# A change to a kernel

A Trainium2 kernel in raw Bass. Each change is traced through the code before it is run; then its result is given, and at the end why.

## The inputs

From the reference program:

~~~python
D_MODEL = 1024
BATCH = 1
SEQ = 128
DEPTH = 2
DEC_BATCH = 1
DEC_SEQ = 512
PAST_LEN = 128
GRID_W = 64
ML_HEADS = 4
ML_HEAD_DIM = 128
ML_WIDTH = ML_HEADS * ML_HEAD_DIM
ML_CHUNK = 64
CV_WIDTH = 512
CV_TAPS = 3
NA_HEADS = 8
NA_HEAD_DIM = 64
NA_WIDTH = NA_HEADS * NA_HEAD_DIM
NA_WIN_ROWS = 8
NA_WIN_COLS = 16
NA_QBLOCK = 16
NA_KBAND = 32
N_BRANCH = 3
N_EXPERTS = 16
EC_CAPACITY_FACTOR = 2
MOE_FF = 1024
ROPE_BASE = 10000.0
NORM_EPS = 1e-6
PROJ_SIZES = (ML_WIDTH, ML_WIDTH, ML_WIDTH, ML_WIDTH, 2 * ML_HEADS, 2 * ML_HEADS,
              CV_WIDTH, CV_WIDTH, CV_WIDTH, NA_WIDTH, NA_WIDTH, NA_WIDTH, N_BRANCH * D_MODEL)
PROJ_WIDTH = sum(PROJ_SIZES)
kernel_name = 'hybrid_mlstm_conv_natten_ec_diffusion_step'
~~~

The reference program's inputs, by name, type and shape:

~~~text
x_prompt: float32 [1, 128, 1024]
x_sample: float32 [1, 512, 1024]
c: float32 [1, 1024]
cache_ctx_k: float32 [1, 2, 128, 8, 64]
cache_ctx_v: float32 [1, 2, 128, 8, 64]
state_mlstm_c: float32 [1, 2, 2, 4, 128, 128]
state_mlstm_n: float32 [1, 2, 2, 4, 128]
state_mlstm_m: float32 [1, 2, 2, 4]
c_ctx: float32 [1024]
ada_w: float32 [2, 1024, 6144]
ada_b: float32 [2, 6144]
norm1_g: float32 [2, 1024]
norm2_g: float32 [2, 1024]
w_in: float32 [2, 1024, 8208]
b_in: float32 [2, 8208]
ml_fbias: float32 [2, 2, 4]
ml_out_g: float32 [2, 512]
cv_w: float32 [2, 3, 512]
na_q_g: float32 [2, 64]
na_k_g: float32 [2, 64]
na_rpb: float32 [2, 8, 15, 31]
w_pa: float32 [2, 512, 1024]
w_pb: float32 [2, 512, 1024]
w_pc: float32 [2, 512, 1024]
w_o: float32 [2, 1024, 1024]
w_router: float32 [2, 1024, 16]
w_gate: float32 [2, 16, 1024, 1024]
w_up: float32 [2, 16, 1024, 1024]
w_down: float32 [2, 16, 1024, 1024]
~~~

## The kernel

This version passes the check below. Parts that the changes do not touch are left out, as marked.

~~~python
import concourse.bass as bass
from concourse import mybir
from contextlib import ExitStack
import numpy as np
F32 = mybir.dt.float32
F32R = mybir.dt.float32r
ALU = mybir.AluOpType
ACT = mybir.ActivationFunctionType
AX = mybir.AxisListType
P = 128
D = 1024
KD = D // P
DEPTH = 2
TP, TS = 128, 512
T = TP + TS
HALF = T // 2
# ... lines 17 to 21 left out
WB = 512
KB = WB // P
# ... lines 24 to 41 left out
Q_BV = 98
NPRM = Q_BV + 2 * WB
B_MQ, B_MK, B_MO, B_CB, B_CC, B_CH, B_NQ, B_NK, B_GT = 0, 4, 12, 16, 20, 24, 28, 32, 40
K_ID, K_ONE, K_BLK, K_ROT, K_COS, K_SIN = 0, 128, 256, 384, 512, 1024
K_TRI, K_IOTA, K_SEL = 1536, 1792, 1856
NCONST = 1858
NSLOT = 4
CHUNK = 2048
# ... lines 50 to 56 left out
R_CONV = R_NV + 2
R_MERGE = R_CONV + 6
R_O = R_MERGE + 18
R_EXP = R_O + 4
EXP_CHUNKS = 12
FFN_CHUNKS = NE * EXP_CHUNKS
NW = 3
SPLITS = list(range(R_MQ, R_MERGE)) + [R_MERGE + 3 * (g // 2) + 2 * (g % 2) for g in range(12)] \
    + list(range(R_O, R_O + 4))
MIX_SPLITS = len(SPLITS)
assert MIX_SPLITS % 2 == 0
RING_LAYER = R_EXP + FFN_CHUNKS
assert ADA_FIRST == 2 * NSLOT and FFN_CHUNKS % NW == 0
# ... lines 70 to 72 left out
def ring_slot(l, q):
    return (l * RING_LAYER + q) % NSLOT
def ring_uses(l, q):
    return (l * RING_LAYER + q) // NSLOT
# ... lines 77 to 79 left out
assert ada_of(3 * KD - 1)[-1] == len(ADA_ALL) - 1
class Signal:
    def __init__(self, sem, per_layer, unit=1):
        self.sem, self.per_layer, self.unit = sem, per_layer, unit
    def at(self, l, k):
        return self.sem, (l * self.per_layer + k) * self.unit
def step_program(nc, xT, cond, const, prm, rowp, biasT, ckT, cv, c0, ada_w, w_in, w_pa, w_pb, w_pc,
                 w_o, w_router, w_gate, w_up, w_down, yT, new_k, new_v, new_cn, new_m, nv_dram, x_dram):
    with ExitStack() as ctx:
        def sb(name, shape, dtype=F32):
            return ctx.enter_context(nc.sbuf_tensor(name, shape, dtype))
        def signal(name, per_layer, unit=1):
# ... lines 92 to 97 stand in the diff
        with nc.sbuf_tensor("x", [P, KD, T], F32) as x:
            pass
        h_hi = sb("h_hi", [P, KD, T], F32R)
        with nc.sbuf_tensor("h", [P, KD, T], F32) as h:
            pass
        with nc.sbuf_tensor("w_third", [P, 2, CHUNK], F32R) as w_third:
# ... lines 104 to 110 stand in the diff
        silu_c = sb("silu_c", [P, KD, 32])
        apar = sb("apar", [P, DEPTH, NADA])
# ... lines 113 to 127 left out
        ARENA, FF_REST = 21760, 1408
        arena_space = ExitStack()
        arena = arena_space.enter_context(nc.sbuf_tensor("arena", [P, ARENA], F32))
        arena_space.close()
        M_HI = 11520
        with ExitStack() as overlay:
# ... lines 134 to 139 stand in the diff
        xg_lo = sb("xg_lo", [P, KD, 4, CAP], F32R)
        act_hi = sb("act_hi", [P, KD, CAP], F32R)
# ... lines 142 to 144 left out
        scat_s = sb("scat_s", [P, TS], F32R)
# ... lines 146 to 148 left out
        FF_AT = ARENA - FF_REST
        ps = ctx.enter_context(nc.psum_tensor("ps", [P, 8, 512], F32))
        def view(at, *shape, store=arena, size=ARENA):
            n = int(np.prod(shape))
            assert at + n <= size
            a = store[:, at:at + n]
            if len(shape) == 1:
                return a
            names = "abcd"[:len(shape)]
            return a.rearrange("p (%s) -> p %s" % (" ".join(names), " ".join(names)),
                               **{c: s for c, s in zip(names, shape)})
        ident = cst[:, K_ID:K_ID + P]
        ones = cst[:, K_ONE:K_ONE + P]
        blkones = cst[:, K_BLK:K_BLK + P]
        rotate = cst[:, K_ROT:K_ROT + P]
        cosT = cst[:, K_COS:K_COS + TS]
        sinT = cst[:, K_SIN:K_SIN + TS]
        iota = cst[:, K_IOTA:K_IOTA + CAP_S]
        def tri(d):
            return cst[:, K_TRI + d * P:K_TRI + (d + 1) * P]
# ... lines 169 to 175 left out
        Y_TOP = ARENA - KB * T
        y_ml = view(Y_TOP, KB, T)
        y_na = view(Y_TOP - KB * T, KB, T)
        y_cv = view(Y_TOP - 2 * KB * T, KB, T)
# ... lines 180 to 192 left out
        rope_tmp = view(W_AT + 2560, TS)
        vw = view(W_AT, 8, VX)
        ktok = rstd[:, 0:WB].rearrange("p (a b) -> p a b", a=HM)
        qi = view(W_AT + 4096, 2, TS)
# ... lines 197 to 201 left out
        assert H_AT + HM * NTILE + 8 <= Y_TOP
        h_ml = view(Y_TOP, HM, NTILE, P)
# ... lines 204 to 210 left out
        vband = view(11264, 2, 2, WB)
        probT = view(13312, 2, NKEY)
        att_tok = rstd[:, 0:WB]
        NA_C = 14080
        cks = view(NA_C, KB, P)
        cvs = view(NA_C + 512, WB)
        nvp = view(NA_C + 1024, WB)
        nvst = view(NA_C + 1536, 2, WB)
        assert NA_C + 2560 <= Y_TOP - KB * T
        cc_t = view(0, KB, T)
# ... lines 221 to 226 stand in the diff
        def ff(at, *shape):
            return view(at, *shape, store=arena_rest, size=FF_REST)
# ... lines 229 to 241 left out
        xg_f = par[:, Q_BV:Q_BV + 2 * 4 * CAP].rearrange("p (a e c) -> p a e c", a=2, e=4)
        wra = par[:, Q_BV + 2 * 4 * CAP:Q_BV + 2 * 4 * CAP + 2 * KD * NE].rearrange("p (g k e) -> p g k e", g=2, k=KD)
        w_his = [w_hi[:, 0, :], w_hi[:, 1, :], w_third[:, 0, :]]
        w_los = [w_lo[:, 0, :], w_lo[:, 1, :], w_third[:, 1, :]]
        slot_landed = [semaphore(f"slot{s}_landed") for s in range(NSLOT)]
        slot_used = [semaphore(f"slot{s}_used") for s in range(NSLOT)]
# ... lines 248 to 270 left out
        unit_full = signal("unit_full", 1)
# ... lines 272 to 309 left out
        yml_ready = signal("yml_ready", KB)
# ... lines 311 to 324 left out
        att_scaled = signal("att_scaled", 5)
        out_turned = signal("out_turned", 5)
# ... lines 327 to 333 stand in the diff
        tok_ps = signal("tok_ps", 10)
        tok_copied = signal("tok_copied", 10)
# ... lines 336 to 365 left out
        ff_hi_ready = signal("ff_hi_ready", FFN_CHUNKS)
# ... lines 367 to 375 left out
        pool_passed = semaphore("pool_passed")
# ... lines 377 to 393 left out
        U_GATE, U_ADA, U_Y = [], {}, []
# ... lines 395 to 409 left out
        unit_full.per_layer = full_before[-1]
        act_emptied.per_layer = act_before[-1]
        dve_emptied.per_layer = dve_before[-1]
        def bank(u):
            return 2 * ((u - U_WO) % 3) if U_WO <= u < U_WO + KD else 2 * (u % 4)
        def filled(l, u):
            return unit_full.at(l, full_before[u] + 1)
# ... lines 417 to 440 left out
        def ff_slot(l, g):
            return ring_slot(l, R_EXP + g)
        def ff_landed(l, g):
            return slot_landed[ff_slot(l, g)], (ring_uses(l, R_EXP + g) + 3) * 16
        def ff_lo_ready(l, g):
            return slot_used[ff_slot(l, g)], ring_uses(l, R_EXP + g) + 1
        def ff_hi_free(l, g):
            if g < 2:
                return hi_used[g], (l + 1) * (MIX_SPLITS // 2) + 1
            return ff_hi_used[g % NW].at(l, g // NW)
        def ff_lo_free(l, g):
            if g < 2:
                return lo_used[g], (l + 1) * (MIX_SPLITS // 2) + 1
            return ff_done[g % NW].at(l, g // NW)
# ... lines 455 to 458 left out
        def _(sp):
            def load(l, q, src):
                s = ring_slot(l, q)
                if l == 0 and q < NSLOT:
                    sp.wait_ge(ada_ps, ADA_FIRST - NSLOT + q + 1)
                else:
                    sp.wait_ge(slot_used[s], ring_uses(l, q))
                n = src.shape[2]
                dst = ring[:, s, 0:src.shape[1] * n].rearrange("p (k n) -> p k n", n=n)
                sp.dma_start(dst, src).then_inc(slot_landed[s], 16)
            def rows_of(w, c, n=CC):
                return w.rearrange("(k p) n -> p k n", p=P)[:, :, c:c + n]
            sp.dma_start(cond_in[:, :, :], cond.rearrange("(k p) c -> p k c", p=P)).then_inc(cond_loaded, 16)
            for n in range(ADA_FIRST):
                if n >= NSLOT:
                    sp.wait_ge(ada_ps, n - NSLOT + 1)
                sp.dma_start(ring[:, n % NSLOT, :].rearrange("p (k n) -> p k n", n=CC),
                             rows_of(ada_w[0, :, :], CC * n)).then_inc(slot_landed[n % NSLOT], 16)
            for l in range(DEPTH):
# ... lines 478 to 486 left out
                for j in range(2):
                    for b, c in enumerate((C_CC, C_CH, C_CB)):
                        load(l, R_CONV + 3 * j + b, rows_of(win_l, c + CC * j))
                for b, w in enumerate((w_pa, w_pb, w_pc)):
                    for j in range(2):
                        first = R_MERGE + 6 * b + 3 * j
# ... lines 493 to 495 left out
                for j in range(4):
                    load(l, R_O + j, rows_of(w_o[l, :, :], CC * j))
                for e in range(NE):
                    for c, (w, kh, nh) in enumerate(expert_chunks):
                        load(l, R_EXP + EXP_CHUNKS * e + c,
                             rows_of(w[l, e, 512 * kh:512 * (kh + 1), :], 512 * nh, 512))
        @block.gpsimd
        def _(pool):
            def split(l, q0, count=2):
                first = SPLITS.index(q0)
                for si in range(first, first + count):
                    q, b = SPLITS[si], si % 2
                    s = ring_slot(l, q)
                    n = KD * GC if R_G <= q < R_G + 2 else CHUNK
                    pool.wait_ge(slot_landed[s], (ring_uses(l, q) + 3) * 16)
                    pool.wait_ge(hi_used[b], l * (MIX_SPLITS // 2) + si // 2 + 1)
                    pool.wait_ge(lo_used[b], l * (MIX_SPLITS // 2) + si // 2 + 1)
                    pool.sem_inc(pool_passed, 1)
                    pool.tensor_copy(w_hi[:, b, 0:n], ring[:, s, 0:n]).then_inc(hi_ready, 1)
# ... lines 515 to 520 stand in the diff
                if l:
                    pool.dma_start(x_dram, x[:, :, :]).then_inc(x_saved.sem, 16)
                pool.dma_start(par[:, :], prm[l, :, NADA:]).then_inc(params_in.sem, 16)
                pool.dma_start(rowpar[:, :], rowp[l, :, :]).then_inc(params_in.sem, 16)
# ... lines 525 to 530 stand in the diff
                split(l, R_MV)
                pool.wait_ge(*rows_ready.at(l, 1))
                pool.sem_inc(pool_passed, 1)
# ... lines 534 to 537 left out
                pool.sem_inc(pool_passed, 1)
                pool.dma_start(new_cn[l, :, :, :].rearrange("g d v -> d g v"), cout).then_inc(state_out.sem, 16)
                pool.wait_ge(*nd_ready.at(l, 2 * HM))
                pool.sem_inc(pool_passed, 1)
# ... lines 542 to 546 left out
                for t in range(NTILE):
                    pool.wait_ge(*nv_staged.at(l, t + 1))
                    pool.sem_inc(pool_passed, 1)
                    if t == 0:
                        pool.wait_ge(*head_normed.at(l, 8))
                        pool.sem_inc(pool_passed, 1)
# ... lines 553 to 560 left out
                pool.sem_inc(pool_passed, 1)
# ... lines 562 to 569 left out
                for n in (2, 3):
                    pool.wait_ge(*att_ps.at(l, n))
                    pool.sem_inc(pool_passed, 1)
                    band_load(n)
                split(l, R_CONV + 2, SPLITS.index(R_O) + 2 - SPLITS.index(R_CONV + 2))
                pool.wait_ge(*filled(l, U_WO - 1))
                if l:
                    pool.wait_ge(*x_saved.at(l - 1, 1))
                pool.sem_inc(pool_passed, 1)
                pool.dma_start(x[:, :, :], x_dram if l else xT.rearrange("(k p) t -> p k t", p=P))\
                    .then_inc(x_back.sem, 16)
                split(l, R_O + 2)
                for t in range(NTILE):
                    pool.wait_ge(*tok_copied.at(l, 2 * t + 2))
                    pool.tensor_tensor(tok_lo[:, t, :], h_tok[:, t, :], tok_hi[:, t, :].bitcast(F32),
                                       ALU.subtract).then_inc(tok_low.sem, 1)
# ... lines 586 to 589 left out
            pool.wait_ge(*state_out.at(DEPTH - 1, 3))
            pool.wait_ge(*nv_stored[0].at(DEPTH - 1, 3))
# ... lines 592 to 607 stand in the diff
                    for k in range(nk):
                        last = pe.matmul(ps[:, bank(u) + half, 0:HALF], weights(k),
                                         acts(k)[:, half * HALF:(half + 1) * HALF],
                                         start=(k == 0), stop=(k == nk - 1))
                return last.then_inc(unit_full.sem, 1)
            def split_chunk(l, q, n=CC):
                si = SPLITS.index(q)
                s = ring_slot(l, q)
                pe.wait_ge(hi_ready, l * MIX_SPLITS + si + 1)
                pe.wait_ge(slot_used[s], ring_uses(l, q) + 1)
                return (si % 2,) + tuple(w[:, si % 2, 0:KD * n].rearrange("p (k n) -> p k n", n=n)
                                         for w in (w_hi, w_lo))
            def leave(b):
                pe.drain()
                pe.sem_inc(hi_used[b], 1)
                pe.sem_inc(lo_used[b], 1)
            def split_unit(l, u, hi, lo, f0, fresh=False, acts=(h_hi, h_lo)):
                if not U_WO <= u < U_WO + KD:
                    free_unit(l, u)
                elif u >= U_WO + 3:
                    pe.wait_ge(*emptied(l, u - 3))
                for half in range(2):
                    at = slice(half * HALF, (half + 1) * HALF)
                    for k in range(KD):
                        if fresh and half == 0:
                            pe.wait_ge(*h_split.at(l, k + 1))
                        for part, (w, a) in enumerate(((hi, acts[0]), (hi, acts[1]), (lo, acts[0]))):
                            last = pe.matmul(ps[:, bank(u) + half, 0:HALF], w[:, k, f0:f0 + P], a[:, k, at],
                                             start=(k == 0 and part == 0), stop=(k == KD - 1 and part == 2))
                return last.then_inc(unit_full.sem, 1)
# ... lines 638 to 643 left out
            def release(s):
                pe.drain()
                pe.sem_inc(slot_used[s], 1)
            def project_tokens(l, q, u0):
                two = {}
                for t, j in [(t, 0) for t in range(4)] + [(t, 1) for t in range(4)] + [(4, 0), (4, 1)]:
# ... lines 650 to 659 left out
                    if j == 1:
                        last.then_inc(unit_full.sem, 1)
                for b, _, _ in two.values():
                    leave(b)
            def rope_rows(l, u0, src, first):
                for i in range(HM):
                    free_unit(l, u0 + i)
                    pe.wait_ge(*emptied(l, u0 - HM + i))
                    pe.matmul(ps[:, bank(u0 + i), :], rotate, src[:, i, TP:T], start=True, stop=True)\
                        .then_inc(unit_full.sem, 1)
# ... lines 670 to 673 left out
            def turn_heads(l):
                for hd in range(HM):
# ... lines 676 to 680 left out
                    last.then_inc(unit_full.sem, 1)
# ... lines 682 to 701 left out
            def ada_first():
                for n in range(ADA_FIRST):
                    s = n % NSLOT
                    pe.wait_ge(slot_landed[s], (n // NSLOT + 1) * 16)
# ... lines 706 to 800 left out
            def attention(l):
# ... lines 802 to 820 left out
                def turn(s, a):
                    if a >= 2:
                        pe.wait_ge(*act_turned.at(l, 2 * s + a - 1))
                    elif s:
                        pe.wait_ge(*dve_turned.at(l, 2 * (s - 1) + a + 1))
                        if a == 0 and s >= 3:
                            pe.wait_ge(*att_copied.at(l, (s - 1) // 2))
# ... lines 828 to 878 left out
                turn_out(4)
            def convolution(l):
# ... lines 881 to 893 stand in the diff
                            for f in range(2):
                                dt = 4 * j + 2 * g + f
                                i = b * KD + dt
                                split_unit(l, U_GATE[i], hi, lo, f * P)
                                ada = ada_of(i) if l == 0 else ()
# ... lines 899 to 911 stand in the diff
                def blank(b, n, **kw):
                    return pe.matmul(ps[:, b, 0:n], ident[0:32, :], ident[0:32, 32:32 + n], **kw)
# ... lines 914 to 921 left out
                def products(k):
                    pe.wait_ge(*emptied(l, U_WO + k))
                    for t in range(NTILE):
                        pe.matmul(ps[:, 6, t * NE:(t + 1) * NE], x[:, k, t * P:(t + 1) * P],
                                  wra[:, min(t, 1), k, :], start=False, stop=False)
                    pe.wait_ge(*mixed_sq.at(l, k + 1))
                    for t in range(NTILE):
                        pe.matmul(ps[:, 7, t:t + 1], h[:, k, t * P:(t + 1) * P], ones[:, 0:1],
                                  start=False, stop=False)
# ... lines 931 to 933 left out
                for j in range(4):
                    b, hi, lo = split_chunk(l, R_O + j)
                    for f in range(2):
                        split_unit(l, U_WO + 2 * j + f, hi, lo, f * P, acts=(merged_hi, merged_lo))
# ... lines 938 to 947 stand in the diff
            def route(l):
# ... lines 949 to 966 left out
                pe.sem_inc(pe_passed, 1)
# ... lines 968 to 1032 left out
            def expert(l, e):
                quad, i = e // 4, e % 4
                for c, (w, kh, nh) in enumerate(expert_chunks):
# ... lines 1036 to 1053 left out
                    pe.wait_ge(*ff_hi_ready.at(l, g + 1))
# ... lines 1055 to 1060 left out
                    last.then_inc(ff_hi_used[g % NW].sem, 1)
                    pe.wait_ge(*ff_lo_ready(l, g))
# ... lines 1063 to 1065 left out
                    last.then_inc(ff_done[g % NW].sem, 1)
# ... lines 1067 to 1088 left out
            for b in range(2):
                pe.sem_inc(hi_used[b], 1)
                pe.sem_inc(lo_used[b], 1)
            pe.wait_ge(cond_ready, 1)
            pe.wait_ge(const_loaded, 16)
            for l in range(DEPTH):
# ... lines 1095 to 1110 left out
                pe.sem_inc(pe_passed, 1)
# ... lines 1112 to 1133 left out
                pe.wait_ge(*att_copied.at(l, 5))
# ... lines 1135 to 1151 left out
        def _(act):
            def gathered_hi(l, quad, dt):
# ... lines 1154 to 1158 left out
                for g, at in ((1, slice(0, CAP_S)), (0, slice(CAP_S, CAP))):
# ... lines 1160 to 1162 left out
                act.activation(xg_hi[:, dt, :, :], xg_f[:, dt % 2, :, :], ACT.Copy).then_inc(xg_hi_ready.sem, 1)
            def outputs(l, e, half):
                act.wait_ge(*chunk_done(l, EXP_CHUNKS * e + 10 + half))
                at = slice(half * 512, (half + 1) * 512)
                act.activation(y_hi[64 * (e % 2):64 * (e % 2) + CAP_S, at], ps[0:CAP_S, half, :], ACT.Copy)\
# ... lines 1168 to 1183 stand in the diff
                        half = (c - 5) // 4
                        act.wait_ge(*chunk_done(l, EXP_CHUNKS * e + 3 + 4 * half))
                        act.activation(silu_t[0:CAP, :], ps[0:CAP, 3 + 2 * half, :], ACT.Silu)\
                            .then_inc(silu_ready.sem, 1)
                    if c in (7, 10):
                        half = (c - 7) // 3
                        act.wait_ge(*actT_ps.at(l, 2 * e + half + 1))
                        act.activation(act_hi[:, 4 * half:4 * half + 4, :].rearrange("p f c -> p (f c)"),
                                       ps[:, 7, 0:4 * CAP], ACT.Copy).then_inc(actT_hi.sem, 1)
                    if c == 11 and i < 3:
                        act.wait_ge(*scat_ps.at(l, 3 * quad + i + 1))
                        if i == 1:
                            act.activation(scat_p, ps[:, 2, 0:TP], ACT.Copy).then_inc(scat_ready.sem, 1)
                        else:
                            act.activation(scat_s[:, :], ps[:, 2, :], ACT.Copy).then_inc(scat_ready.sem, 1)
# ... lines 1199 to 1207 left out
            def root_mean(l):
                act.wait_ge(*x_ss.at(l, 1))
                act.activation(cols(rstd[:, :]), ps[:, 2:4, 0:HALF], ACT.Sqrt, bias=eps[:, :], scale=1.0 / D)\
                    .then_inc(x_root.sem, 1)
            def norm_x(l):
                act.wait_ge(*scale_ready.at(l, 1))
                for k in range(KD):
# ... lines 1215 to 1221 left out
                    act.activation(h_hi[:, k, :], h[:, k, :], ACT.Copy).then_inc(h_ready.sem, 1)
            def empty(l, u, out, bias, func=ACT.Identity, scale=1.0):
                act.wait_ge(*filled(l, u))
                return act.activation(cols(out), pair_ps(u), func, bias=bias, scale=scale)\
                    .then_inc(act_emptied.sem, 1)
            def empty_queries(l, u, out, bias):
                act.wait_ge(*filled(l, u))
# ... lines 1229 to 1239 left out
            def head_roots(l, u0, tmp, scale):
                for i in range(KB):
                    empty(l, u0 + i, tmp[:, i, :], eps[:, :], ACT.Sqrt, scale)
                    act.drain()
                    act.sem_inc(root_ready.sem, 1)
            def mlstm(l):
# ... lines 1246 to 1263 left out
                def exponentials(s):
# ... lines 1265 to 1268 left out
                    act.activation(qi[:, s % 2, :], ps[:, 4 + d, :], ACT.Exp,
                                   bias=par[:, Q_M0 + d * HM + hd:Q_M0 + d * HM + hd + 1]).then_inc(qe_ready.sem, 1)
# ... lines 1271 to 1279 left out
                def copy_nums(s):
# ... lines 1281 to 1284 left out
                    act.activation(nums[hd % 2][:, 4 * d:4 * d + 4, :].rearrange("p (a b) c -> p a (b c)", a=2),
                                   ps[:, 6:8, 0:2 * VX], ACT.Copy).then_inc(num_copied.sem, 1)
# ... lines 1287 to 1314 left out
            def attention(l):
# ... lines 1316 to 1324 left out
                def copy(s, a):
                    w = TP if asteps[s][0] is None else NKEY
                    act.wait_ge(*turned.at(l, 4 * s + a + 1))
                    act.activation(probT[:, a, 0:w], ps[:, 4 + a, 0:w], ACT.Copy).then_inc(act_turned.sem, 1)
                act.wait_ge(*head_normed.at(l, 8))
                act.wait_ge(*yml_ready.at(l, KB))
                bias_load(0)
                bias_load(1)
                for s in range(10):
# ... lines 1334 to 1337 left out
                    exp(s, 1)
                    exp(s, 2)
# ... lines 1340 to 1345 stand in the diff
                act.dma_start(ada_slot[:, a % 2, :].rearrange("p (k n) -> p k n", n=CC),
                              ada_w[l, :, :].rearrange("(k p) n -> p k n", p=P)[:, :, CC * c:CC * (c + 1)])\
                    .then_inc(ada_landed[a % 2], 16)
            def ada_copy(n):
# ... lines 1350 to 1352 left out
                act.activation(mod_row(n), ps[:, ada_bank(n), 0:CC], ACT.Copy).then_inc(ada_copied, 1)
            act.dma_start(x[:, :, :], xT.rearrange("(k p) t -> p k t", p=P)).then_inc(x_loaded, 16)
            act.dma_start(cst[:, :], const).then_inc(const_loaded, 16)
# ... lines 1356 to 1359 left out
            for l in range(DEPTH):
# ... lines 1361 to 1382 left out
                act.activation(acol[:, :, :, :].rearrange("p a b c -> p (a b c)"), ps[:, 0, 0:80], ACT.Copy)
# ... lines 1384 to 1406 left out
                    empty(l, u_conv(i, 0), cc_t[:, i, :], bcol(B_CC + i))
                if l == 0:
# ... lines 1409 to 1415 stand in the diff
                    for n in ada_of(i) if l == 0 else ():
                        ada_copy(n)
# ... lines 1418 to 1430 left out
                for n in range(2 * NTILE):
                    t, half = n // 2, n % 2
                    act.wait_ge(*tok_ps.at(l, n + 1))
                    at = slice(half * 512, (half + 1) * 512)
                    act.activation(tok_hi[:, t, at], ps[:, n % 4, :], ACT.Copy, scale=rcol[:, t:t + 1])
# ... lines 1436 to 1441 stand in the diff
                    expert(l, e)
# ... lines 1443 to 1446 left out
        def _(dve):
# ... lines 1448 to 1453 left out
            def rope(l, u0, dst):
                for i in range(HM):
                    dve.wait_ge(*filled(l, u0 + i))
                    dve.tensor_tensor(rope_tmp, ps[:, bank(u0 + i), :], sinT, ALU.mult).then_inc(dve_emptied.sem, 1)
# ... lines 1458 to 1461 left out
            def gate_rows(l):
# ... lines 1463 to 1465 left out
                dve.wait_ge(*filled(l, U_G))
                dve.tensor_scalar(cols(row_ig[0:8, :]), ps[0:8, bank(U_G):bank(U_G) + 2, 0:HALF], rowpar[:, 0:1],
                                  None, ALU.add).then_inc(dve_emptied.sem, 1)
                b = bank(U_G + 1)
                dve.wait_ge(*filled(l, U_G + 1))
# ... lines 1471 to 1585 left out
            def heads_out(l):
                for hd in range(HM):
                    u = U_TURN + hd
                    dve.wait_ge(*emptied(l, U_MO + hd))
                    dve.wait_ge(*filled(l, u))
# ... lines 1591 to 1596 left out
                    dve.sem_inc(yml_ready.sem, 1)
# ... lines 1598 to 1604 left out
            def add_row_bias(l, u, out, at):
                dve.wait_ge(*filled(l, u))
                return dve.tensor_tensor(out, ps[:, bank(u), :], par[:, Q_BV + at:Q_BV + at + WB], ALU.add)
            def attention(l):
                def maxima(s):
# ... lines 1610 to 1615 left out
                    for a in range(4):
                        dve.wait_ge(*score_ps.at(l, 4 * s + a + 1))
                        dve.sem_inc(dve_passed, 1)
# ... lines 1619 to 1639 left out
                def copy_out(nb):
                    dve.wait_ge(*out_turned.at(l, nb + 1))
                    src = ps[:, 4, :].rearrange("p (j q) -> p j q", j=KB)
                    if nb == 0:
                        last = dve.tensor_copy(y_na[:, :, 0:TP], src)
                    else:
                        n = nb - 1
                        for j in range(KB):
                            last = dve.tensor_copy(
                                y_na[:, j, TP:T].rearrange("p (r c) -> p r c", c=GRID)[:, :, n * QB:(n + 1) * QB],
                                src[:, j, :].rearrange("p (r c) -> p r c", c=QB))
                    last.then_inc(att_copied.sem, 1)
                maxima(0)
                for s in range(10):
# ... lines 1654 to 1658 left out
                    copy(s, 3)
                    if s % 2 == 0 and s:
# ... lines 1661 to 1666 stand in the diff
                    dve.memset(u_pad[:, lo:lo + 1], 0.0)
                dve.memset(u_pad[:, TP + 1:TP + 2], 0.0)
                dve.memset(u_pad[:, T + 3:T + 4], 0.0)
                for j in range(2):
                    for f in range(2):
# ... lines 1672 to 1675 left out
                        dve.wait_ge(*filled(l, u))
                        dve.scalar_tensor_tensor(cols(ct), pair_ps(u), par[:, Q_BIN + B_CH + i:Q_BIN + B_CH + i + 1],
# ... lines 1678 to 1682 left out
                        for tap_at in range(3):
                            tap = par[:, Q_CW + 4 * tap_at + i:Q_CW + 4 * tap_at + i + 1]
# ... lines 1685 to 1692 left out
                    for f in range(2):
                        i = 2 * j + f
                        u = u_conv(i, 2)
                        dve.wait_ge(*filled(l, u))
                        dve.scalar_tensor_tensor(cols(y_cv[:, i, :]), pair_ps(u),
                                                 par[:, Q_BIN + B_CB + i:Q_BIN + B_CB + i + 1],
# ... lines 1699 to 1701 left out
                    dve.sem_inc(conv_done.sem, 2)
            def merge(l):
# ... lines 1704 to 1709 stand in the diff
                    dve.wait_ge(*filled(l, U_Y[i]))
                    out = merged[:, dt, :] if i < KD else prod_t
                    dve.tensor_tensor(cols(out), pair_ps(U_Y[i]), cols(gate_t[:, i % 2, :]), ALU.mult)\
# ... lines 1713 to 1717 left out
                    if i >= 2 * KD:
                        dve.tensor_copy(merged_hi[:, dt, :], merged[:, dt, :])
                        dve.drain()
                        dve.tensor_tensor(merged_lo[:, dt, :], merged[:, dt, :], merged_hi[:, dt, :].bitcast(F32),
                                          ALU.subtract)
                        dve.drain()
                    dve.sem_inc(merged_ready.sem, 1)
# ... lines 1725 to 1729 left out
            def mix_in(l):
# ... lines 1731 to 1735 left out
                for k in range(KD):
                    u = U_WO + k
                    b = bank(u)
                    dve.wait_ge(*filled(l, u))
# ... lines 1740 to 1745 left out
            def route(l):
# ... lines 1747 to 1761 left out
                dve.tensor_tensor(aff[:, :, :], aff[:, :, :], smax[:, :, None].to_broadcast([P, NTILE, NE]),
                                  ALU.subtract).then_inc(logit_shift.sem, 1)
# ... lines 1764 to 1790 left out
            def picks(l, quad):
                lat = [P, NTILE - 1, 4, CAP_S]
                con = [P, 4, 32]
                four = slice(4 * quad, 4 * quad + 4)
# ... lines 1795 to 1801 left out
            def gathered_lo(l, quad, dt):
                dve.wait_ge(*xg_hi_ready.at(l, KD * quad + dt + 1))
                dve.tensor_tensor(xg_lo[:, dt, :, :], xg_f[:, dt % 2, :, :], xg_hi[:, dt, :, :].bitcast(F32),
                                  ALU.subtract).then_inc(xg_ready.sem, 1)
            def output_lows(l, e, half):
                rows, at = slice(64 * (e % 2), 64 * (e % 2) + CAP_S), slice(half * 512, (half + 1) * 512)
                dve.wait_ge(*y_hi_ready.at(l, 2 * e + half + 1))
                dve.tensor_tensor(y_lo[rows, at], ps[0:CAP_S, half, :], y_hi[rows, at].bitcast(F32),
                                  ALU.subtract).then_inc(y_lo_ready.sem, 1)
# ... lines 1811 to 1816 left out
                last.then_inc(context_added.sem, 1)
            def add_latent(l, pair, dt):
# ... lines 1819 to 1834 stand in the diff
                        dve.wait_ge(*gate_ps.at(l, quad + 1))
                        dve.tensor_copy(gate_col[0:CAP, :], ps[0:CAP, 2, 0:4]).then_inc(gate_col_ready.sem, 1)
# ... lines 1837 to 1851 left out
                    if c in (7, 10):
                        half = (c - 7) // 3
                        dve.wait_ge(*actT_hi.at(l, 2 * e + half + 1))
                        at = slice(4 * half, 4 * half + 4)
                        dve.tensor_tensor(act_lo[:, at, :].rearrange("p f c -> p (f c)"), ps[:, 7, 0:4 * CAP],
                                          act_hi[:, at, :].rearrange("p f c -> p (f c)").bitcast(F32),
                                          ALU.subtract).then_inc(actT_ready.sem, 1)
# ... lines 1859 to 1882 left out
            for l in range(DEPTH):
# ... lines 1884 to 1892 left out
                dve.tensor_scalar(gq[:, :], par[:, Q_GQ:Q_GQ + 1], DN ** -0.5, None, ALU.mult)
                dve.drain()
                for k in range(KD):
# ... lines 1896 to 1901 stand in the diff
                for t in range(NTILE):
                    dve.wait_ge(*filled(l, U_MV + t))
                    dve.tensor_tensor(mvx[:, t, :, 0:P],
                                      ps[:, bank(U_MV + t), :].rearrange("p (h v) -> p h v", h=HM),
                                      par[:, Q_BV:Q_BV + WB].rearrange("p (h v) -> p h v", h=HM), ALU.add)\
                        .then_inc(dve_emptied.sem, 1)
                dve.memset(mvx[:, :, :, P:VX], 1.0)
                dve.tensor_copy(c0x[:, :, P], par[:, Q_N0:Q_N0 + 8])
# ... lines 1910 to 1913 left out
                for t in range(NTILE):
                    if t in (0, 2):
                        norm_heads(l, KB, nk, ml_tmp, lambda i: par[:, Q_GK:Q_GK + 1],
# ... lines 1917 to 1920 left out
                    add_row_bias(l, U_NV + t, out, WB).then_inc(dve_emptied.sem, 1)
                    dve.drain()
                    dve.sem_inc(nv_staged.sem, 1)
                for b in range(2):
                    dve.memset(bias_t[:, b, :, WINK:NKEY], 0.0)
# ... lines 1926 to 1936 stand in the diff
                for half in range(2):
                    output_lows(l, NE - 1, half)
# ... lines 1939 to 1942 left out
                dve.sem_inc(layer_x.sem, 1)
def constants():
    k = np.zeros((P, NCONST), np.float32)
# ... lines 1946 to 1949 left out
    half = 32
    freqs = (np.float32(10000.0) ** (-np.arange(half, dtype=np.float32) / np.float32(half))).astype(np.float32)
    t = np.arange(TS)
    for b, pos in enumerate(((t // GRID).astype(np.float32), (t % GRID).astype(np.float32))):
        ang = freqs[:, None] * pos[None, :]
        for s in range(2):
            at = 64 * b + 32 * s
            k[at:at + 32, K_COS:K_COS + TS] = np.cos(ang)
            k[at:at + 32, K_SIN:K_SIN + TS] = np.sin(ang)
# ... lines 1959 to 2027 left out
~~~

## The check

Each version is built for the chip and then run in the instruction-level simulator with its race detector on. The run must end, and the outputs must be finite and agree with the reference within bounds. A version can fail by a data race, a semaphore race, a deadlock, NaN or inf, wrong values, a read of memory that it has not written, or a refusal by the build. The simulator fills memory that was never written with NaN and refuses most reads of bytes that still belong to an earlier tile.

## Change 1, to the kernel above

~~~diff
--- before.py
+++ after.py
@@ -92,6 +92,8 @@
             return Signal(ctx.enter_context(nc.semaphore(name)), per_layer, unit)
         def semaphore(name):
             return ctx.enter_context(nc.semaphore(name))
+        with nc.sbuf_tensor("ring_r", [P, NSLOT, CHUNK], F32R) as ring_r:
+            pass
         ring = sb("ring", [P, NSLOT, CHUNK])
         w_hi = sb("w_hi", [P, 2, CHUNK], F32R)
         w_lo = sb("w_lo", [P, 2, CHUNK], F32R)
@@ -104,7 +106,11 @@
             with nc.sbuf_tensor("act_row", [P, 2, 512], F32) as act_row:
                 pass
         h_lo = sb("h_lo", [P, KD, T], F32R)
+        with nc.sbuf_tensor("cst_r", [P, NCONST], F32R) as cst_r:
+            pass
         cst = sb("cst", [P, NCONST])
+        with nc.sbuf_tensor("par_r", [P, NPRM], F32R) as par_r:
+            pass
         par = sb("par", [P, NPRM])
         rowpar = sb("rowpar", [8, 4])
         cond_in = sb("cond_in", [P, KD, 2])
@@ -134,6 +140,8 @@
             merged_lo = overlay.enter_context(nc.sbuf_tensor("merged_lo", [P, KD, T], F32R))
             overlay.enter_context(nc.sbuf_tensor("overlay_gap", [P, M_HI - KD * T], F32))
             merged_hi = overlay.enter_context(nc.sbuf_tensor("merged_hi", [P, KD, T], F32R))
+        with nc.sbuf_tensor("arena_r", [P, ARENA], F32R) as arena_r:
+            pass
         tok_hi = sb("tok_hi", [P, NTILE, D], F32R)
         tok_lo = sb("tok_lo", [P, NTILE, D], F32R)
         xg_hi = sb("xg_hi", [P, KD, 4, CAP], F32R)
@@ -221,6 +229,14 @@
         u_pad = view(2560, T + 4)
         conv_t = view(2560 + T + 4, 2, T)
         merged = view(0, KD, T)
+        branch_y = (y_ml, y_cv, y_na)
+        branch_hi = tuple(view(at, KB, T, store=arena_r) for at in (M_HI, Y_TOP, Y_TOP))
+        branch_lo = tuple(view(at, KB, T, store=arena_r) for at in (Y_TOP, Y_TOP - 2 * KB * T, Y_TOP - KB * T))
+        assert M_HI + KB * T <= Y_TOP - 2 * KB * T
+        wp_hi = tuple(a.rearrange("p (k n) -> p k n", k=2)
+                      for a in (par_r[:, Q_BV:Q_BV + 2 * WB], cst_r[:, K_COS:K_COS + 2 * WB]))
+        wp_hi_f = tuple(a.rearrange("p (k n) -> p k n", k=2)
+                        for a in (par[:, Q_BV:Q_BV + 2 * WB], cst[:, K_COS:K_COS + 2 * WB]))
         prod_t = view(5120, T)
         gate_t = view(5120 + T, 2, T)
         assert 5120 + 3 * T <= 7040 and M_HI + KD * T <= Y_TOP - KB * T
@@ -327,7 +343,11 @@
         att_copied = signal("att_copied", 5)
         cc_ready = signal("cc_ready", KB)
         conv_done = signal("conv_done", KB)
-        gate_ready = signal("gate_ready", 24)
+        branch_hi_ready = signal("branch_hi_ready", 3 * KB)
+        branch_ready = signal("branch_ready", 3 * KB)
+        wp_ready = signal("wp_ready", 6)
+        wp_used = signal("wp_used", 6)
+        cos_back = signal("cos_back", 1, 16)
         merged_ready = signal("merged_ready", 24)
         mixed_sq = signal("mixed_sq", KD)
         wra_ready = signal("wra_ready", 1)
@@ -515,6 +535,23 @@
                     pool.drain()
                     pool.tensor_tensor(w_lo[:, b, 0:n], ring[:, s, 0:n], w_hi[:, b, 0:n].bitcast(F32),
                                        ALU.subtract).then_inc(slot_used[s], 1)
+                    if R_MERGE <= q < R_O and (q - R_MERGE) % 3 == 0:
+                        split_branch(l, (q - R_MERGE) // 3)
+            def split_branch(l, n):
+                q = R_MERGE + 3 * n + 1
+                s = ring_slot(l, q)
+                pool.wait_ge(slot_landed[s], (ring_uses(l, q) + 3) * 16)
+                if n or l:
+                    pool.wait_ge(*wp_used.at(l, n))
+                pool.sem_inc(pool_passed, 1)
+                w, w_r = (a[:, s, :].rearrange("p (k n) -> p k n", k=KB) for a in (ring, ring_r))
+                for i in range(2):
+                    pool.tensor_copy(wp_hi[i], w[:, 2 * i:2 * i + 2, :])
+                pool.drain()
+                for i in range(2):
+                    last = pool.tensor_tensor(w_r[:, 2 * i:2 * i + 2, :], w[:, 2 * i:2 * i + 2, :], wp_hi_f[i],
+                                              ALU.subtract)
+                last.then_inc(wp_ready.sem, 1)
             for l in range(DEPTH):
                 pool.dma_start(apar[:, l, :], prm[l, :, 0:NADA]).then_inc(apar_loaded, 16)
             for l in range(DEPTH):
@@ -525,6 +562,8 @@
                 pool.dma_start(wr[:, :, :], w_router[l, :, :].rearrange("(k p) e -> p k e", p=P))\
                     .then_inc(params_in.sem, 16)
                 pool.dma_start(c0x[:, :, 0:P], c0[l, :, :, :].rearrange("g d v -> d g v")).then_inc(params_in.sem, 16)
+                if l:
+                    pool.dma_start(cst[:, K_COS:K_COS + 2 * TS], const[:, K_COS:K_COS + 2 * TS]).then_inc(cos_back.sem, 16)
                 split(l, R_MQ)
                 split(l, R_G)
                 split(l, R_MK)
@@ -592,16 +631,28 @@
             pool.wait_ge(*newk_out.at(DEPTH - 1, 1))
         @block.tensor
         def _(pe):
-            def chunk(l, q, n):
-                s = ring_slot(l, q)
-                pe.wait_ge(slot_landed[s], (ring_uses(l, q) + 3) * 16)
-                return s, ring[:, s, :].rearrange("p (k n) -> p k n", n=n)
             def free_unit(l, u):
                 v = u - 4
                 while l and v >= 0 and units[v] == "ada":
                     v -= 4
                 if v >= 0:
                     pe.wait_ge(*emptied(l, v))
+            def branch_unit(l, b, i):
+                u = U_Y[i]
+                free_unit(l, u)
+                f = slice(i % 4 * P, (i % 4 + 1) * P)
+                q = R_MERGE + 3 * (2 * b + i % KD // 4) + 1
+                w_lows = ring_r[:, ring_slot(l, q), :].rearrange("p (k n) -> p k n", k=KB)
+                for half in range(2):
+                    at = slice(half * HALF, (half + 1) * HALF)
+                    for k in range(KB):
+                        if i % KD == 0 and half == 0:
+                            pe.wait_ge(*branch_ready.at(l, KB * b + k + 1))
+                        highs, lows = wp_hi[k // 2][:, k % 2, f], w_lows[:, k, f]
+                        for part, (w, y) in enumerate(((highs, branch_hi[b]), (highs, branch_lo[b]), (lows, branch_hi[b]))):
+                            last = pe.matmul(ps[:, bank(u) + half, 0:HALF], w, y[:, k, at],
+                                             start=(k == 0 and part == 0), stop=(k == KB - 1 and part == 2))
+                last.then_inc(unit_full.sem, 1)
             def tile_unit(l, u, weights, acts, nk):
                 free_unit(l, u)
                 for half in range(2):
@@ -881,13 +932,7 @@
                 for j in range(2):
                     project(l, R_CONV + 3 * j, [U_CV + 6 * j + v for v in range(6)])
             def merge(l):
-                for b, y in enumerate((y_ml, y_cv, y_na)):
-                    if b == 0:
-                        pe.wait_ge(*yml_ready.at(l, KB))
-                    if b == 1:
-                        pe.wait_ge(*conv_done.at(l, KB))
-                    if b == 2:
-                        pe.wait_ge(*att_copied.at(l, 5))
+                for b in range(3):
                     for j in range(2):
                         for g in range(2):
                             half, hi, lo = split_chunk(l, R_MERGE + 6 * b + 3 * j + 2 * g)
@@ -899,13 +944,13 @@
                                 for n in ada[:1]:
                                     ada_later(n)
                                 if dt % 4 == 0:
-                                    sp, wp = chunk(l, R_MERGE + 6 * b + 3 * j + 1, 512)
-                                tile_unit(l, U_Y[i], lambda k: wp[:, k, dt % 4 * P:(dt % 4 + 1) * P],
-                                          lambda k: y[:, k, :], KB)
+                                    pe.wait_ge(*wp_ready.at(l, 2 * b + j + 1))
+                                branch_unit(l, b, i)
                                 for n in ada[1:]:
                                     ada_later(n)
                             leave(half)
-                        release(sp)
+                        release(ring_slot(l, R_MERGE + 6 * b + 3 * j + 1))
+                        pe.sem_inc(wp_used.sem, 1)
                 if l == 0:
                     ada_turn(len(ADA_ALL) - 1)
             def mix_out(l):
@@ -938,10 +983,9 @@
                         if j == 0 and f == 0:
                             pe.wait_ge(*wra_ready.at(l, 1))
                             shifts()
-                        if 2 * j + f >= 2:
-                            products(2 * j + f - 2)
+                        else:
+                            products(2 * j + f - 1)
                     leave(b)
-                products(KD - 2)
                 products(KD - 1)
                 blank(6, NTILE * NE, start=False, stop=True)
                 blank(7, 8 + 2 * NE, start=False, stop=True).then_inc(logit_ps.sem, 1)
@@ -1168,16 +1212,18 @@
                     .then_inc(y_hi_ready.sem, 1)
                 act.activation(y_p[32 * (e % 4):32 * (e % 4) + CAP_P, at], ps[CAP_S:CAP, half, :], ACT.Copy)\
                     .then_inc(y_p_ready.sem, 1)
+            def high(l, g):
+                act.wait_ge(*ff_landed(l, g))
+                if g != 2 or l:
+                    act.wait_ge(*ff_hi_free(l, g))
+                if g >= NW:
+                    act.wait_ge(*ff_lo_ready(l, g - NW))
+                act.activation(w_his[g % NW], ring[:, ff_slot(l, g), :], ACT.Copy).then_inc(ff_hi_ready.sem, 1)
             def expert(l, e):
                 quad, i = e // 4, e % 4
                 for c in range(EXP_CHUNKS):
-                    g = EXP_CHUNKS * e + c
-                    act.wait_ge(*ff_landed(l, g))
-                    if g != 2 or l:
-                        act.wait_ge(*ff_hi_free(l, g))
-                    if g >= NW:
-                        act.wait_ge(*ff_lo_ready(l, g - NW))
-                    act.activation(w_his[g % NW], ring[:, ff_slot(l, g), :], ACT.Copy).then_inc(ff_hi_ready.sem, 1)
+                    if EXP_CHUNKS * e + c >= NW:
+                        high(l, EXP_CHUNKS * e + c)
                     if e and c < 2:
                         outputs(l, e - 1, c)
                     if c in (5, 9):
@@ -1340,6 +1386,15 @@
                     copy(s, 0)
                     exp(s, 3)
                     copy(s, 1)
+            def branch_highs(l, b):
+                if b == 0:
+                    act.wait_ge(*att_copied.at(l, 5))
+                if b == 1:
+                    act.wait_ge(*conv_done.at(l, KB))
+                if b:
+                    act.wait_ge(*filled(l, U_Y[KD * b - 1]))
+                for k in range(KB):
+                    act.activation(branch_hi[b][:, k, :], branch_y[b][:, k, :], ACT.Copy).then_inc(branch_hi_ready.sem, 1)
             def ada_load(n):
                 l, c = ADA_ALL[n]
                 a = n - ADA_FIRST
@@ -1409,7 +1464,10 @@
                     act.wait_ge(*att_copied.at(l, 5))
                     for n in range(ADA_FIRST, ADA_FIRST + 2):
                         ada_load(n)
+                branch_highs(l, 0)
                 for i in range(3 * KD):
+                    if i in (KD, 2 * KD):
+                        branch_highs(l, i // KD)
                     if i >= 2:
                         act.wait_ge(*merged_ready.at(l, i - 1))
                     empty(l, U_GATE[i], gate_t[:, i % 2, :], bcol(B_GT + i), ACT.Sigmoid)
@@ -1436,6 +1494,8 @@
                     act.activation(h_tok[:, t, at], ps[:, n % 4, :], ACT.Copy, scale=rcol[:, t:t + 1])
                     act.drain()
                     act.sem_inc(tok_copied.sem, 1)
+                for g in range(NW):
+                    high(l, g)
                 for dt in range(KD):
                     gathered_hi(l, 0, dt)
                 for e in range(NE):
@@ -1661,6 +1721,11 @@
                         copy_out(s // 2 - 1)
                 scale(4)
                 copy_out(4)
+            def branch_lows(l, b):
+                for k in range(KB):
+                    dve.wait_ge(*branch_hi_ready.at(l, KB * b + k + 1))
+                    dve.tensor_tensor(branch_lo[b][:, k, :], branch_y[b][:, k, :], branch_hi[b][:, k, :].bitcast(F32),
+                                      ALU.subtract).then_inc(branch_ready.sem, 1)
             def convolution(l):
                 dve.wait_ge(*newk_out.at(l, 1))
                 for lo in (0, TP + 2):
@@ -1704,6 +1769,8 @@
                 for i in range(3 * KD):
                     dt = i % KD
                     ada = ada_of(i) if l == 0 else ()
+                    if i in (KD, 2 * KD):
+                        branch_lows(l, i // KD)
                     if ada and i:
                         mod_add(ada[0] - 1)
                     dve.wait_ge(*emptied(l, U_GATE[i]))
@@ -1819,16 +1886,18 @@
                 dve.wait_ge(*spread_ps.at(l, KD * pair + dt + 1))
                 dve.scalar_tensor_tensor(x[:, dt, TP:T], ps[:, dt % 2, :], mod[:, l, 40 + dt, 1:2], x[:, dt, TP:T],
                                          ALU.mult, ALU.add).then_inc(x_added.sem, 1)
+            def low(l, g):
+                dve.wait_ge(*ff_hi_ready.at(l, g + 1))
+                if g != 2 or l:
+                    dve.wait_ge(*ff_lo_free(l, g))
+                s = ff_slot(l, g)
+                dve.tensor_tensor(w_los[g % NW], ring[:, s, :], w_his[g % NW].bitcast(F32),
+                                  ALU.subtract).then_inc(slot_used[s], 1)
             def expert(l, e):
                 quad, i = e // 4, e % 4
                 for c in range(EXP_CHUNKS):
-                    g = EXP_CHUNKS * e + c
-                    dve.wait_ge(*ff_hi_ready.at(l, g + 1))
-                    if g != 2 or l:
-                        dve.wait_ge(*ff_lo_free(l, g))
-                    s = ff_slot(l, g)
-                    dve.tensor_tensor(w_los[g % NW], ring[:, s, :], w_his[g % NW].bitcast(F32),
-                                      ALU.subtract).then_inc(slot_used[s], 1)
+                    if EXP_CHUNKS * e + c >= NW:
+                        low(l, EXP_CHUNKS * e + c)
                     if e and c < 2:
                         output_lows(l, e - 1, c)
                     if i == 0 and c == 2:
@@ -1896,6 +1965,8 @@
                     dve.wait_ge(*h_ready.at(l, k + 1))
                     dve.tensor_tensor(h_lo[:, k, :], h[:, k, :], h_hi[:, k, :].bitcast(F32), ALU.subtract)\
                         .then_inc(h_split.sem, 1)
+                if l:
+                    dve.wait_ge(*cos_back.at(l - 1, 1))
                 rope(l, U_RQ, mq)
                 gate_rows(l)
                 rope(l, U_RK, mk)
@@ -1926,11 +1997,14 @@
                 dve.drain()
                 attention(l)
                 convolution(l)
+                branch_lows(l, 0)
                 merge(l)
                 mix_in(l)
                 route(l)
                 picks(l, 0)
                 for dt in range(KD):
+                    if dt in (0, 3, 6):
+                        low(l, dt // 3)
                     gathered_lo(l, 0, dt)
                 for e in range(NE):
                     expert(l, e)
~~~

### Trace

**1. Hunks in order.**
- `ring_r`, `cst_r`, `par_r`, `arena_r`: F32R names opened and closed directly before `ring`, `cst`, `par`, and at the arena base.
- `branch_hi`/`branch_lo` views, and `wp_hi` over `par[Q_BV:]` and the cos/sin part of `cst`.
- Signals: `gate_ready` out; `branch_hi_ready`, `branch_ready`, `wp_ready`, `wp_used`, `cos_back` in.
- Pool: `split_branch`; a cos/sin reload when `l` is nonzero.
- PE: `chunk` out, `branch_unit` in; three waits removed from `merge`; `products` one step earlier in `mix_out`.
- ACT: `high` hoisted for g=0..2; `branch_highs`.
- DVE: `branch_lows`, `low` hoisted, a `cos_back` wait.

**2. Do the new names cover the same bytes?** Each alias is closed immediately before its partner is allocated, with the same shape and a 4-byte element. After `overlay` exits, `arena_r` opens at the base that `arena` had. `NPRM = Q_BV + 2 * WB`, so `par_r[:, Q_BV:Q_BV + 1024]` ends at the tensor's end. `cst` columns 512..1536 are exactly cos plus sin; `ident`, `rotate` and `tri` lie outside. The views agree and the permanent stack does not grow.

**3. Arena ranges.** KB*T = 2560, Y_TOP = 19200, y_na at 16640, y_cv at 14080. `branch_hi[0]` is 11520..14080, meeting the assert exactly. `branch_lo[0]` lies over y_ml; `branch_hi[1]` and `branch_hi[2]` reuse 19200; `branch_lo[1]` and `branch_lo[2]` lie over y_cv and y_na.
Range 11520..14080 held `vband` and `probT`. ACT waits `att_copied.at(l, 5)`, which follows PE's last turned output, so those reads have ended. `merged_hi` (11520..16640) is first written at i=16, after `filled(l, U_Y[16])`; by then PE is through branches 0 and 1.

**4. Branch handshake, k=0, 2, 3.** ACT copies block k and increments `branch_hi_ready`. DVE waits `KB * b + k + 1`, then subtracts in place over the block ACT has finished reading. PE waits the matching `branch_ready`. Input and output coincide exactly, and `tensor_tensor` has no two-port split mode in the Trainium skill's VectorE page, so the in-place form is sound.
For b=1, is 19200 free? ACT waits `filled(l, U_Y[7])`, and matmuls complete in order, so `branch_lo[0]` has been read. For b=2 the wait is on U_Y[15]. The y sources: ACT's `attention` waits `yml_ready`, b=1 waits `conv_done`, and y_na is covered by `att_copied`. These replace the waits removed from PE.

**5. Deadlock at i=8?** ACT needs Y7 from PE. PE's Y7 needs older units emptied, which ACT and DVE do at i≤7. DVE's `branch_lows(1)` needs only ACT. PE's gate 8 then branch unit 8 need nothing later than that, the `ada` steps of layer 0 apart. At i=16 the shape repeats. No cycle appears in the printed lines; the body of `ada_later` is left out.

**6. `split_branch`.** For n=0, l=0 there is no `wp_used` wait. Who still reads `par[Q_BV:]` or cos? DVE's row biases and rope; Pool has already waited `nv_staged.at(l, t + 1)` for all five tiles, which DVE raises after a drain behind those reads. For n=1 `wp_used` is 1, raised after PE's `release` drain; for l=1, n=0 it is 6.
Pool drains between the high copies and the subtract. The last subtract carries the increment, and GpSimd is FIFO, with completion requiring all cores. The lows go into the ring slot, and SP reloads it only after PE's `slot_used`.
Pool cycle: group n waits for PE to finish group n-1, whose second gate chunk Pool split before. It progresses. Indices match: `wp_hi[i]` holds k = 2i and 2i+1, and PE reads `wp_hi[k // 2][:, k % 2, f]`.

**7. Cos/sin and `wra`.** Layer 1's reload is issued after Pool passed `tok_copied.at(0, 10)`, downstream of all merge matmuls. `cos_back.at(0, 1)` is 16, which DVE waits before `rope`. `wra` and `xg_f` share `par[Q_BV:]`; the writer of `wra` is left out, but it signals `wra_ready` for `mix_out`. DVE's merge loop ends after `filled(l, U_Y[23])`; a write placed after that loop is safe.

**8. `branch_unit` operands.** Stationary is 128 F32R columns, moving is 320 F32R columns, output 320 fp32 in one bank. Start is set on k=0 part 0 and stop on k=3 part 2 for each bank. One increment per unit keeps `filled` right. High·high, high·low and low·high match the existing split arithmetic.

**9. `mix_out`.** Trips give units 0, shifts; unit 1, products 0; through unit 7, products 6; then products 7. Each k occurs once. `products(0)` now stands before chunk 0's `leave`. It waits DVE, which needs Pool's x load. Pool issues that load before `split(l, R_O + 2)`, hence before needing this `leave`. Closed.

**10. Hoisted `high`.** g=0 and 1 wait `hi_used` past the last mixing chunk. For g=2 in layer 0 there is no free-wait: `if g != 2 or l`. `w_third` shares bytes with `h` and `h_lo`. Is `h` still read? PE's last printed reads are in `products`, before `logit_ps`; `tok_hi` scaling by `rcol` should come after those sums.
Remaining suspicion: Pool reads `h_tok` for `tok_lo`, and ACT no longer passes the first gather before `high(l, 2)`. If `h_tok` lay over `h`, Pool's read and ACT's write would be unordered. Its definition is left out. The 5120 floats could equally lie over `xg_hi` and `xg_lo`, which are written after the gather. This stays unproved.

**11. Hoisted `low`.** DVE's low 0 needs ACT's high 0, issued earlier than `gathered_hi`. Lows 1 and 2 come at dt=3 and dt=6. In experts, g≥3 waits `ff_lo_ready(l, g - NW)`, already raised. Each g is handled once, since the loops skip g<3.

**12. Weighing.** The printed changes are ordered throughout. The riskiest new access is the overwrite of cos/sin by split weights, closed by `nv_staged` in layer 0 and `dve.wait_ge(*cos_back.at(l - 1, 1))` in layer 1. The open exposure is `high(l, 2)` into `w_third` beside an unseen `h_tok`, which would be a data race. The forecast is a pass, with that reservation.

Verdict before the run: it passes the check (chance of passing: 63 in 100).

### Result

The version read memory that it had not written, or went out of bounds.

~~~text
RuntimeError: Attempt to read data for sbuf tensor par (id: 19) accessed memory that's potentially conflicting with
  - par_r (line 112, 
~~~

## Trying a fix

The message reports a read through `par` (id 19) of bytes that now belong to `par_r` (line 112); its text is cut after that line number. `split_branch` first writes the highs through `wp_hi[0]`, a view of `par_r[:, Q_BV:Q_BV + 2 * WB]`. After `pool.drain()` its subtract reads those bytes through `wp_hi_f[0]`, a view of `par`. Equal addresses do not make the read legal: the write moved ownership. The change's `wp_hi_f` lines set this off, and `wp_hi_f[1]` repeats the slip with `cst` over `cst_r`. The repair must read the highs as F32 under the name that wrote them. `wp_hi[i].bitcast(F32)` does so for both halves, as `w_hi[:, b, 0:n].bitcast(F32)` already does. The printed `ring_r` and `arena_r` results are already read under their own names.

~~~diff
--- before.py
+++ after.py
@@ -236,6 +236,4 @@
         wp_hi = tuple(a.rearrange("p (k n) -> p k n", k=2)
                       for a in (par_r[:, Q_BV:Q_BV + 2 * WB], cst_r[:, K_COS:K_COS + 2 * WB]))
-        wp_hi_f = tuple(a.rearrange("p (k n) -> p k n", k=2)
-                        for a in (par[:, Q_BV:Q_BV + 2 * WB], cst[:, K_COS:K_COS + 2 * WB]))
         prod_t = view(5120, T)
         gate_t = view(5120 + T, 2, T)
@@ -550,5 +548,5 @@
                 pool.drain()
                 for i in range(2):
-                    last = pool.tensor_tensor(w_r[:, 2 * i:2 * i + 2, :], w[:, 2 * i:2 * i + 2, :], wp_hi_f[i],
+                    last = pool.tensor_tensor(w_r[:, 2 * i:2 * i + 2, :], w[:, 2 * i:2 * i + 2, :], wp_hi[i].bitcast(F32),
                                               ALU.subtract)
                 last.then_inc(wp_ready.sem, 1)
~~~

Both subtracts now read `par_r` and `cst_r`, the names the copies wrote, so this refusal should go. The bytes, waits, semaphore counts and space stay the same. Layer 1 reloads all of `par` and the cos/sin columns of `cst` before their printed uses there. What remains is a fault the stop may have hidden: the left-out writer of `wra`, or `high(l, 2)` into `w_third` beside the unseen `h_tok`. A pass is the likelier outcome. Chance of passing: 80 in 100.

The patched version passed the check.

The pass confirms that no further fault shows in this check, neither in the left-out `wra` writer nor in `high(l, 2)`; nothing was run on a chip. The patch only quiets the check: `wp_hi[i].bitcast(F32)` reads the same bytes as F32 after the same drain. It gives up no part of the change. The `par` and `cst` halves were not tested apart, and the printed code shows no other place to mend.

## Why change 1 failed

The rule comes from the check's text: most reads are refused while their bytes still belong to an earlier tile; here the read was refused even though both names share the address and the read is ordered after the write. Before the change there was no such read: PE multiplied the chunk straight from `ring`, with no second name.

Only the checker objects, as far as the code shows: copy and subtract span the same partitions, so each Q7 core reads what it wrote, with the drain between.

The trace in hindsight. Step 2 asked whether the new names cover the same bytes and ended "The views agree". For this check shared bytes are what makes a refusal possible, not a proof of safety. Step 6 then covered "Pool drains between the high copies and the subtract" and took order as enough, without asking under which name the operand is read. The printed code showed the accepted form: the subtract in `split`, just above `split_branch`, reads `w_hi[:, b, 0:n].bitcast(F32)`, and `branch_lows` reads `branch_hi[b][:, k, :].bitcast(F32)`.

These numbers recount correctly: 11520 + 2560 = 14080 = 19200 - 5120, 16 for `cos_back`, 6 for `wp_used`. Step 10 left a race open between `high(l, 2)` and Pool's read of `h_tok`; the patched version keeps that order and passed, so the check finds no such fault there. Step 11 calls `ff_lo_ready(l, g - NW)` already raised for every g from 3 on; no printed line shows that, and the wait is needed, since `high(l, g)` overwrites the highs that DVE's `low(l, g - NW)` reads. Step 12 named the overwrite of cos/sin as the riskiest new access; the access that failed was the read-back of the split weights.

To carry over. When a change adds a second tensor name over the same bytes for another dtype, list for each read the name that last wrote those bytes; most reads back under the other name are refused by this simulator even when address and order are right, while a bitcast of the written name was accepted here.
